# A change to a kernel

A Trainium2 kernel in raw Bass. Each change is traced through the code before it is run; then its result is given, and at the end why.

## The inputs

From the reference program:

~~~python
D_MODEL = 1024
BATCH = 1
SEQ = 256
DEPTH = 1
GRID_W = 64
CTX_LEN = 256
MIX_W = D_MODEL
F_GROUPS = 4
F_DIM = D_MODEL // 8
FOURIER_W = F_GROUPS * F_DIM
GDN_HEADS = 4
GDN_DK = D_MODEL // 8
GDN_DV = D_MODEL // 8
QK_W = GDN_HEADS * GDN_DK
V_W = GDN_HEADS * GDN_DV
IN_W = FOURIER_W + 2 * QK_W + 2 * V_W + 4 * GDN_HEADS
SHORT_CONV = 3
CHUNK = 64
D_FF = ((8 * D_MODEL // 3 + 127) // 128) * 128
EPS = 1e-6
DEPTH_2 = 2
Q_BLOCK = 128
ROPE_BASE = 10000.0
RET_HEADS = 4
RET_DK = 128
RET_DV = 256
RET_QK = RET_HEADS * RET_DK
RET_V = RET_HEADS * RET_DV
LRU_WIDTH = D_MODEL
LRU_BLOCKS = 8
LRU_BW = LRU_WIDTH // LRU_BLOCKS
CONV_W = 4
LRU_C = 8.0
FOX_HEADS = 8
FOX_DH = 128
FOX_W = FOX_HEADS * FOX_DH
D_FF_2 = 4 * D_MODEL
N_BRANCH = 3
SPLITS = (RET_QK, RET_QK, RET_V, RET_V, LRU_WIDTH, LRU_WIDTH, FOX_W, FOX_W, FOX_W, FOX_HEADS, N_BRANCH * D_MODEL)
D_IN = 2 * RET_QK + 2 * RET_V + 2 * LRU_WIDTH + 3 * FOX_W + FOX_HEADS + N_BRANCH * D_MODEL
def setup_inputs(seed=0):
    out = dict(first_inputs(seed))
    for name, value in second_inputs(seed + 1).items():
        if name != "x":
            out[name + "_2"] = value
    return out
def setup_inputs(seed=0):
    import zlib
    import numpy as np
    out = dict(_drawn_inputs(seed))
    spreads = {}
    factors = {'c_ctx': 3.913, 'conv_b_2': 3.066, 'lru_b_a_2': 38.095, 'lru_b_x_2': 8.0, 'ctx': 2.678}
    for name, (base, spread) in spreads.items():
        noise = np.random.default_rng([zlib.crc32(name.encode()), seed]).standard_normal(out[name].shape)
        drawn = base * np.exp(spread * noise) if base else spread * noise
        out[name] = jnp.asarray(drawn.astype(out[name].dtype))
    for name, factor in factors.items():
        out[name] = (out[name] * factor).astype(out[name].dtype)
    return out
~~~

## The kernel

This version passes the check below. Parts that the changes do not touch are left out, as marked.

~~~python
import math
from contextlib import ExitStack
import numpy as np
import concourse.bass as bass
from concourse import mybir
P = 128
D = 1024
KT = D // P
T = 256
TT = T // P
EPS = 1e-6
CH = 2048
# ... lines 13 to 15 left out
GRID_W = 64
ROWS = T // GRID_W
HEADS = 4
MLP_B = 4096 // P
LRU_C = 8.0
N_Q, N_KV, N_UZ = 0, 2, 6
N_OUT1, N_UP, N_DOWN = 10, 14, 36
N_LAYER = 47
(L_FQK, L_FV, L_RQK, L_RV, L_LX, L_RG, L_FOXO, L_LY, L_LRU, L_G2, L_RETO, L_G0, L_LRUO, L_G1, L_WOUT, L_MLP) = (
    0, 8, 12, 16, 20, 24, 28, 32, 36, 37, 41, 45, 49, 53, 57, 61)
# ... lines 26 to 28 left out
LAYER_CH = 93
# ... lines 30 to 48 left out
C_ID, C_TRIU, C_ONES, C_OMEAN = 0, 128, 256, 384
N_COMMON = 512
A_TRIL, A_STR, A_LVL, A_CC, A_SC, A_CL, A_SL = 0, 128, 384, 384 + 14 * 128, 384 + 15 * 128, 384 + 16 * 128, 384 + 16 * 128 + 512
# ... lines 52 to 54 left out
N_CU = max(N_CA, N_CB)
# ... lines 56 to 64 left out
def build_program(nc, io, layers=LAYERS):
    f32, f32r = mybir.dt.float32, mybir.dt.float32r
    ALU, ACT, AX = mybir.AluOpType, mybir.ActivationFunctionType, mybir.AxisListType.X
# ... lines 68 to 71 left out
    with ctx:
# ... lines 73 to 90 left out
        F = [room(8192) for _ in range(4)]
# ... lines 92 to 98 left out
        cu = new("consts_stage", [P, N_CU])
# ... lines 100 to 114 left out
        sm = new("smalls", [P, 12, 32])
        room((64 - place[0]) % 256)
        A = [room(8192) for _ in range(7)]
        assert (A[0] - F[0]) % 256 == 0
        print_left = 229344 - place[0]
        ident, triu, ones, omean = (cc[:, o:o + P] for o in (C_ID, C_TRIU, C_ONES, C_OMEAN))
        ps = ctx.enter_context(nc.psum_tensor("ps", [P, 8, 512], f32))
        sems = {}
        def S(name):
            if name not in sems:
                sems[name] = ctx.enter_context(nc.semaphore(name))
            return sems[name]
# ... lines 127 to 129 left out
        class Order:
            def __init__(self, eng, name):
                self.eng, self.sem, self.n = eng, S(name), 0
            def mark(self, ins):
                ins.then_inc(self.sem, 1)
                self.n = self.n + 1
# ... lines 136 to 138 left out
        def bc(ap, n):
            ap = ap.unsqueeze(len(ap.shape))
            return ap.to_broadcast(list(ap.shape[:-1]) + [n])
        def bmid(ap, n):
            ap = ap.unsqueeze(1)
            return ap.to_broadcast([ap.shape[0], n, ap.shape[2]])
        def flat(ap):
            s = ap.shape
            return ap if len(s) == 2 else ap.rearrange("p a b -> p (a b)") if len(s) == 3 else ap.rearrange("p a b c -> p (a b c)")
# ... lines 148 to 153 left out
        uz = at("uz", [P, 8, T], A[3])
        y_kv = at("y_kv", [P, 8, 2, T], A[4])
        y_q = at("y_q", [P, 4, T], A[6])
        th_kv = at("th_kv", [P, 8, 2, T], A[0])
        th_q = at("th_q", [P, 4, T], A[0] + 16384)
        k_tok = at("k_tok", [P, 4, 4, P], F[0])
        v_tok = at("v_tok", [P, 4, 4, P], F[1])
        q_tok = at("q_tok", [P, 2, 4, P], F[2])
        sq_kq = at("sq_kq", [P, 16, P], A[0])
        sq_q = at("sq_q", [P, 8, P], A[1])
        kT = at("kT", [P, 4, 4, P], A[1])
        qT = at("qT", [P, 2, 4, P], F[2] + 4096)
        attnT = at("attnT", [P, 2, 2, 4, P], A[2])
        U = at("U", [P, 2, 4, 4, P], A[4])
        Bm = at("Bm", [P, 4, 4, P], A[0])
# ... lines 169 to 171 left out
        X = at("X", [P, 4, 4, 64], F[3])
        dec = at("dec", [P, 2, 4, P], F[3])
        dem = at("dem", [P, 2, 4, P], F[3] + 4096)
        St = at("state", [P, 2, 4, P], A[0])
        o_tok = at("o_tok", [P, 2, 4, P], A[0] + 4096)
# ... lines 177 to 203 left out
        s01 = at("s01", [P, 2 * KT, T], A[0])
# ... lines 205 to 214 left out
        fox_s = at("fox_s", [P, 8, 384], A[4])
# ... lines 216 to 222 stand in the diff
            return o if o <= L_LRU else o - 1
        LAYER_J = 80
# ... lines 225 to 260 left out
        def _(pe):
            mm, tr = nc.tensor.matmul, nc.tensor.transpose
# ... lines 263 to 274 left out
            def feat_chunk(wp, bank, s, ready=None):
# ... lines 276 to 321 left out
            def job(fn, n0, j0, count, s, strict=False):
                def four(i, m):
                    for c in range(m):
                        begin(i + (n0 + c), i + (j0 + c), strict and isinstance(i, int) and i + c == 0)
                        fn((n0 + c) % 2, (j0 + c) % 2, s).then_inc(S("chunk_done"), 1)
                if count >= 8:
                    if strict:
                        four(0, 4)
                        with pe.Fori(1, count // 4) as i:
                            four(i * 4, 4)
                    else:
                        with pe.Fori(0, count // 4) as i:
                            four(i * 4, 4)
                    if count % 4:
                        four(count // 4 * 4, count % 4)
                else:
                    four(0, count)
# ... lines 339 to 351 left out
                    last.then_inc(S("norm_ms"), 1)
# ... lines 353 to 359 stand in the diff
                first, n, bank = [x for x in ADA_BATCH if x[0] <= i < x[0] + x[1]][0]
                j = i - first
                for c in range(2):
                    pe.wait_ge(S(f"ada_loaded{c}"), 16 * (i + 1))
                    for k in range(KT):
                        strip = k % 4 * 32
                        last = mm(ps[strip:strip + 32, bank, c * T:(c + 1) * T], cs_wide[:, k, 32 - 3 * j:64 - 3 * j],
                                  ada_raw[:, c, k * T:(k + 1) * T], start=j == 0 and c == 0 and k < 4,
                                  stop=j == n - 1 and k >= 4, skip_group_check=True)
                    last.then_inc(S("ada_used"), 1)
            def ada_tr(b):
                first, n, bank = ADA_BATCH[b]
                r = 0 if 2 * first + ADA_FIRST < 24 else 2
                pe.wait_ge(S("ada_rows"), b + 1)
                for c in range(4):
                    last = mm(ps[:, bank, c * 8:c * 8 + n], rows[:, c * P:(c + 1) * P], sel[:, r:r + 3 * n - 2:3], start=True, stop=True)
                last.then_inc(S("ada_cols"), 1)
# ... lines 377 to 407 left out
            for c in range(4):
# ... lines 409 to 421 left out
                feat_chunk(n % 2, bank, 0).then_inc(S("chunk_done"), 1)
# ... lines 423 to 455 stand in the diff
            for t in range(4):
                mm(ps[:, 7, t * 8:t * 8 + 4], triu, g_[:, t, 0:4], start=True, stop=True)
                mm(ps[:, 7, t * 8 + 4:t * 8 + 8], tril, g_[:, t, 4:8], start=True, stop=True)
                last = mm(ps[:, 7, 32 + t * 8:32 + t * 8 + 8], ones, g_[:, t, :], start=True, stop=True)
# ... lines 460 to 468 stand in the diff
                    bank = MAT_BANK[e % 2]
                    if e > 1:
                        pe.wait_ge(S("mat_ev"), e - 1)
                    for h in range(HEADS):
                        mm(ps[:, bank, h * P:(h + 1) * P], kT[:, t, h, :], kT[:, t, h, :], start=True, stop=True)
                    if t >= 2:
                        for h in range(HEADS):
                            mm(ps[:, bank + 1, h * P:(h + 1) * P], kT[:, t, h, :], qT[:, t - 2, h, :], start=True, stop=True)
                    for h in range(HEADS):
                        col = d * 4 + h
# ... lines 479 to 486 stand in the diff
                    pcol, rcol = (0, 1) if d == 0 else (1, 0)
                    def half(ap, which):
                        return ap.rearrange("p (g two s) -> p g two s", two=2, s=size)[:, :, which, :]
                    if lvl == 6:
# ... lines 491 to 504 left out
                    for g in range(4):
                        if lvl > 0:
                            pe.wait_ge(S("inv_u"), d * 28 + (lvl - 1) * 4 + g + 1)
                        for h in range(HEADS):
                            for r in (0, 64):
# ... lines 510 to 519 stand in the diff
                        for h in range(HEADS):
# ... lines 521 to 524 left out
                    for g in range(4):
                        pe.wait_ge(S("inv_t"), d * 20 + (lvl - 1) * 4 + g + 1)
                        for h in range(HEADS):
                            for r in (0, 64):
                                last = mm(ps[r:r + 64, 4 + g, h * 64:(h + 1) * 64], Tm[r:r + 64, g, h, :],
# ... lines 530 to 535 stand in the diff
                    e = st * 2 + d
                    t = (st if d == 0 else [1, 0, 3, 2][st])
                    if st > 0:
                        pe.wait_ge(S("scan_s"), e - 1)
                    for h in range(HEADS):
                        last = mm(ps[:, 4 + d, h * P:(h + 1) * P], kT[:, t, h, :], St[:, d, h, :], start=True, stop=True)
                    if t >= 2:
                        if st == 3:
                            pe.wait_ge(S("scan_o"), 2 * (d + 1))
# ... lines 545 to 551 stand in the diff
                    pe.wait_ge(S("scan_r"), e + 1)
# ... lines 553 to 559 stand in the diff
                    pe.wait_ge(S("scan_v"), e + 1)
                    for h in range(HEADS):
                        last = mm(ps[:, 4 + d, h * P:(h + 1) * P], k_tok[:, t, h, :], v2[:, d, h, :], start=True, stop=True)
                    if st >= 2:
                        pe.wait_ge(S("scan_o"), (st - 2) * 4 + d * 1 + 1)
# ... lines 565 to 573 stand in the diff
            for g in range(4):
# ... lines 575 to 598 left out
            pe.wait_ge(S("evicted"), J_OUT1)
            for c in range(4):
                begin(N_OUT1 + c, None)
                feat_chunk((N_OUT1 + c) % 2, c, 1).then_inc(S("chunk_done"), 1)
# ... lines 603 to 612 stand in the diff
                    pe.wait_ge(S("lo_ready"), i + (N_UP + c + 1))
                    pe.wait_ge(S("evicted"), J_UP if first else i + (J_UP + c - 3))
# ... lines 615 to 621 left out
            down = [(i // FB, i % FB, N_DOWN + i // 16, i % 16) for i in range(KT * FB)]
# ... lines 623 to 630 stand in the diff
                    pe.wait_ge(S("evicted"), J_UP + 19)
                if o == 2 and k == 0:
                    pe.wait_ge(S("evicted"), J_DOWN)
# ... lines 634 to 639 left out
                elif o % 2 == 1 and k == FB - 1:
                    last.then_inc(S("down_done"), 1)
# ... lines 642 to 653 stand in the diff
                        more = {"ready": ready} if c == 0 and ready is not None else {}
                        fn((n0 + off + c) % 2, (j0 + JL(off) + c) % 2, src, **more).then_inc(S("chunk_done"), 1)
                        if c < len(after) and after[c]:
                            after[c]()
                nlf = sm[:, 1, 0:16].rearrange("p (t h) -> p t h", t=2)
                def ff_rows():
                    pe.wait_ge(S("sw_wide"), 2 + L)
                    pe.wait_ge(S("ff_h"), L + 1)
# ... lines 662 to 665 left out
                def cum():
# ... lines 667 to 669 left out
                    mm(ps[:, 7, 24:32], triu, nlf[:, 1, :], start=False, stop=True).then_inc(S("cum_mm"), 1)
# ... lines 671 to 726 left out
                def ret_tr():
# ... lines 728 to 730 left out
                    for b in range(8):
                        for t in range(2):
                            last = tr(ps[:, 4 + b // 2, b % 2 * T + t * P:b % 2 * T + t * P + P],
                                      o_[:, t, b // 2, b % 2 * P:b % 2 * P + P], ident)
# ... lines 735 to 741 stand in the diff
                group(tok_chunk, L_RV, 1, [None, lambda: fox_tr(0), lambda: fox_tr(4), fox_out])
                group(feat_chunk, L_LX, 1, [rope])
                group(feat_chunk, L_RG, 1, [ret_scores, None, None, ret_out])
                group(feat_chunk, L_FOXO, 0, ready=ar + 2)
# ... lines 746 to 750 left out
                for b in (4, 5, 6, 7, 0, 1, 2, 3, 8, 9, 10, 11, 12, 13, 14, 15):
                    if b == 2:
                        pe.wait_ge(S("evicted"), j0 + JL(L_LRU))
# ... lines 754 to 764 left out
                for c in range(4):
# ... lines 766 to 769 left out
                    else:
# ... lines 771 to 779 stand in the diff
                    if hf == 0:
                        begin(n, j)
                        mod_chunk(n % 2, j % 2, 1, 4 + 2 * L).then_inc(S("chunk_done"), 1)
                        job(feat_chunk, n + 1, j + 1, 3, 1)
# ... lines 784 to 788 left out
                    for c in range(8):
                        begin(n + 8 + c, None)
                        deep_chunk((n + 8 + c) % 2, c, hf, ready=all_ready if c == 0 else None).then_inc(S("chunk_done"), 1)
# ... lines 792 to 798 stand in the diff
            def prep(n, s4, s2, o=0):
# ... lines 800 to 809 left out
                act_(w_hi[:, s2, o:CH], raw[:, s4, o:CH], ACT.Copy).then_inc(S("hi_ready"), 1)
            def prep_halves(n):
                act.wait_ge(S(f"raw_loaded{n % RAW}"), n // RAW * 16 + 16)
                act.wait_ge(S("chunk_done"), n - 1)
                act_(w_hi[:, n % 2, 0:CH // 2], raw[:, n % RAW, 0:CH // 2], ACT.Copy).then_inc(S("half_hi"), 1)
# ... lines 815 to 818 left out
            def job(n0, j0, count, dst, func=ACT.Copy, scale=1.0, sl=slice(0, 512), hook=None):
                def four(i, m):
                    for c in range(m):
                        n = n0 + c + 2
                        if isinstance(i, int):
                            prep(i + n, (i + n) % RAW, (i + n) % 2)
                        else:
                            prep((i + n, i * (16 // RAW) + (n // RAW * 16 + 16)), n % RAW, n % 2)
                        if hook:
                            hook(i, c)
                        else:
                            evict(dst(i + c), (j0 + c) % 2, i + (n0 + c), func, scale, ps[:, (j0 + c) % 2, sl])
                looped = loop_part(n0, count)
                if looped:
                    with act.Fori(0, looped // 4) as i:
                        four(i * 4, 4)
                for r in range(looped, count, 4):
                    four(r, min(4, count - r))
# ... lines 837 to 863 left out
            def ada_rows(b):
                first, n, bank = ADA_BATCH[b]
                act.wait_ge(S("ada_used"), 2 * (first + n))
                if b >= 1:
                    act.wait_ge(S("ada_cols"), b)
                act_(rows[:, :], ps[:, bank, :], ACT.Copy).then_inc(S("ada_rows"), 1)
            def ada_out(b):
                first, n, bank = ADA_BATCH[b]
                m = ADA_FIRST + 2 * first
                act.wait_ge(S("ada_cols"), b + 1)
                act_(mod_raw[:, m // 24, m % 24 * 2:m % 24 * 2 + 4 * n].rearrange("p (j c) -> p j c", c=4),
                     ps[:, bank, 0:32].rearrange("p (c j) -> p j c", c=4)[:, 0:n, :], ACT.Copy).then_inc(S("ada_out"), 1)
# ... lines 876 to 889 left out
            for c in range(2):
# ... lines 891 to 895 left out
                act_(pre_q[:, 2 * c:2 * c + 2, 1:T + 1], ps[:, n % 2, :].rearrange("p (b t) -> p b t", b=2), ACT.Copy)\
                    .then_inc(S("evicted"), 1)
                if c == 0:
                    mod_hi(1, xc, None, act_hi[0])
            for c in range(4):
                n = N_KV + c
                prep(n + 2, (n + 2) % RAW, n % 2)
                if c == 0:
                    act.wait_ge(S("ab_rows_mm"), 1)
                    act_(ab_rows[:, :], ps[:, 7, :], ACT.Copy).then_inc(S("ab_rows"), 1)
                if c == 2:
                    act.wait_ge(S("ab_abs"), 1)
                    act_(sm[:, 2, :], sm[:, 2, :], ACT.Tanh, scale=0.5)
                    act_(sm[:, 3, :], sm[:, 3, :], ACT.Exp, scale=-1.0)
                    act_(sm[:, 4, 0:8], V("a_log", 8), ACT.Exp).then_inc(S("ab_act"), 1)
                act.wait_ge(S("chunk_done"), n + 1)
# ... lines 912 to 946 stand in the diff
                        if i < 16:
                            act_(flat(Uc[:, i % 4, :, :]), ps[:, 4 + i % 4, 0:T], ACT.Copy).then_inc(S("inv_u"), 1)
                        else:
# ... lines 950 to 956 stand in the diff
            act_(th_z[:, :, :], uz[:, 4:8, :], ACT.Tanh, scale=0.5).then_inc(S("z_tanh"), 1)
            act_(o_sq[:, :, :], o_tok[:, :, :, :].rearrange("p t h n -> p (t h) n"), ACT.Square).then_inc(S("o_sq"), 1)
            act.wait_ge(S("o_ss"), 1)
            act_(sm[:, 5, 0:8], sm[:, 5, 0:8], ACT.Sqrt, scale=1.0 / P, bias=eps[:, :]).then_inc(S("o_std"), 1)
            act.wait_ge(S("four_mm"), 1)
            act_(m1[:, :, :, :].rearrange("p (a g) m n -> p a (g m n)", a=2), ps[:, 4:6, :], ACT.Copy).then_inc(S("four_ev"), 1)
# ... lines 963 to 967 left out
            act_(yfd[:, 0:4, :].rearrange("p (a b) t -> p a (b t)", a=2), ps[:, 4:6, :], ACT.Copy).then_inc(S("split_src"), 1)
# ... lines 969 to 1003 left out
            def up_mid(i, c):
                act.wait_ge(S("evicted"), i + (J_UP + c - 1))
                act_(mid_hi1[:, bass.ds(i + (c - 2), 1), :], gm[:, c % 2:c % 2 + 1, :], ACT.Copy).then_inc(S("mid_hi"), 1)
# ... lines 1007 to 1018 left out
            for c in range(11):
# ... lines 1020 to 1030 stand in the diff
                while outs < 4 and (2 * outs * FB + 2 * FB - 1) // 16 == c:
                    done = ("down_done", outs + 1) if outs < 3 else ("chunk_done", n + 1)
# ... lines 1033 to 1036 left out
            for L in range(layers):
                n0, j0 = N_LAYER + L * LAYER_CH, J_LAYER + L * LAYER_J
                ns, sp_ = 5 + 4 * L, 4 * L
                if L == 0:
                    act.dma_start(cu[:, 0:N_CB], io["consts_b"]).then_inc(S("consts_b"), 16)
                norm_x(ns, x, a6, 5 + 8 * L)
                mod_hi(3 + 2 * L, a5, mod[:, 0:8], act_hi[1])
                def group(off, dst, after=(), n0=n0, j0=j0):
                    for c in range(4):
                        n = n0 + off + c
                        prep(n + 2, (n + 2) % RAW, n % 2)
                        evict(dst(c), (j0 + JL(off) + c) % 2, n)
                        if c < len(after) and after[c]:
                            after[c]()
                def to(t):
                    return lambda c: flat(t[:, 2 * c:2 * c + 2, :])
                def hi_of(e, src, hi):
                    return lambda: split(e, src, hi)
                def ff_h(hf):
                    for b in range(4 * hf, 4 * hf + 4):
                        ins = act_(a6[:, b, :], a5[:, b, :], ACT.Identity, bias=mod[:, b:b + 1])
                    if hf == 1:
                        ins.then_inc(S("ff_h"), 1)
                def lam_exp():
# ... lines 1061 to 1115 left out
                def lru_gates(bs):
                    for b in bs:
                        dst = s7 if b < 8 else s8
                        act_(dst[:, b % 8, :], ps[:, b // 2, b % 2 * T:b % 2 * T + T], ACT.Tanh, scale=0.5,
                             bias=gs[:, 3, b:b + 1] if b < 8 else sm[:, 4, b - 8:b - 7]).then_inc(S("lru_ev"), 1)
                def wout_hi(c):
                    act.wait_ge(S("gated"), 12 * L + 9 + c)
                    act_(act_hi[0][:, 2 * c:2 * c + 2, :], s0[:, 2 * c:2 * c + 2, :], ACT.Copy, scale=0.5).then_inc(S("wout_hi"), 1)
# ... lines 1124 to 1135 left out
                    act_(s6[:, :, :], s6[:, :, :], ACT.Sqrt).then_inc(S("lru_sqrt"), 1)
# ... lines 1137 to 1143 stand in the diff
                act.wait_ge(S("mods_done"), 4 + L)
                group(L_RV, lambda c: vtok_r[:, :, c * T:(c + 1) * T], [None, lambda: fox_tr(0), lambda: fox_tr(4), fox_out])
                group(L_LX, to(s8), [fox_split])
# ... lines 1147 to 1207 left out
        def _(dve):
            order = Order(dve, "dve_order")
            tt, ts, stt = nc.vector.tensor_tensor, nc.vector.tensor_scalar, nc.vector.scalar_tensor_tensor
            red = nc.vector.tensor_reduce
# ... lines 1212 to 1223 left out
            def job(n0, count, hook=None):
                def four(i, m):
                    for c in range(m):
                        n = n0 + c + 2
                        prep(i + n, n % RAW, n % 2)
                        if hook:
                            hook(i, c)
                looped = loop_part(n0, count)
                if looped:
                    with dve.Fori(0, looped // 4) as i:
                        four(i * 4, 4)
                for r in range(looped, count, 4):
                    four(r, min(4, count - r))
# ... lines 1237 to 1270 left out
            def residual(k, i, bank, tmp, g):
# ... lines 1272 to 1277 left out
                for q in range(4):
# ... lines 1279 to 1281 left out
                    for b in (2 * q, 2 * q + 1):
                        ins = stt(x[:, b, :], tmp[:, b, :], g[:, b:b + 1], x[:, b, :], ALU.mult, ALU.add)
# ... lines 1284 to 1342 left out
            def conv_kv(c):
                dve.wait_ge(S("evicted"), c + 3)
                for i in range(3):
                    for b in (2 * c, 2 * c + 1):
                        w = V("conv", 1, i * 12 + 4 + b)
                        y, src = y_kv[:, b, :, :], pre_kv[:, b, :, i:T + i]
                        ins = ts(y, src, w, None, ALU.mult) if i == 0 else stt(y, src, w, y, ALU.mult, ALU.add)
# ... lines 1350 to 1364 left out
            def decay_part():
# ... lines 1366 to 1369 left out
                tt(s32(1), s32(0), bmid(tneg, 4), ALU.mult).then_inc(S("g_ready"), 1)
            for c in range(4):
# ... lines 1372 to 1377 left out
                    ab_part()
# ... lines 1379 to 1410 stand in the diff
            dve.wait_ge(S("gc_mm"), 1)
# ... lines 1412 to 1416 left out
            ts(sm[:, 7, :], sm[:, 8, :], -1.0, None, ALU.mult).then_inc(S("gc_ev"), 1)
            dve.wait_ge(S("gc_ev"), 1)
            tril = cu[:, A_TRIL:A_TRIL + P]
            def mat_decay(d, t):
                e, cols = d * 4 + t, slice(t * 8 + d * 4, t * 8 + d * 4 + 4)
                dve.wait_ge(S("mat_mm"), e + 1)
                b6 = ps[:, MAT_BANK[e % 2] + 2, :].rearrange("p (h n) -> p h n", h=4)
                order(tt(dec[:, e % 2, :, :], b6, bc(sm[:, 6, cols], P), ALU.subtract))
                ts(dec[:, e % 2, :, :], dec[:, e % 2, :, :], 0.0, None, ALU.min).then_inc(S("dec_min"), 1)
# ... lines 1426 to 1442 stand in the diff
                    if t < 3:
# ... lines 1444 to 1446 left out
                for lvl in range(7):
# ... lines 1448 to 1452 left out
                    if lvl == 0:
                        dve.wait_ge(S("mat_ev"), 4 * (d + 1))
# ... lines 1455 to 1459 left out
                        for g in range(4):
                            dve.wait_ge(S("inv_x_mm"), d * 28 + g + 1)
                            order(tt(Tm[:, g, :, :], ps[:, 4 + g, 0:T].rearrange("p (h n) -> p h n", h=4), bmid(level(d), 4), ALU.mult))
                            order.mark(tt(Tm[:, g, :, :], bmid(identc, 4), Tm[:, g, :, :], ALU.subtract))
                            tt(Uc[:, g, :, :], bmid(identc, 4), Uc[:, g, :, :], ALU.subtract).then_inc(S("inv_u"), 1)
                        continue
                    if lvl == 6:
# ... lines 1467 to 1472 stand in the diff
                               -1.0, None, ALU.mult).then_inc(S("inv_u"), 1)
                        continue
                    for g in range(4):
                        if lvl == 1:
                            dve.wait_ge(S("inv_u"), d * 28 + g + 1)
                            dve.wait_ge(S("dve_order"), order.n)
                        dve.wait_ge(S("inv_x_mm"), d * 28 + lvl * 4 + g + 1)
                        tt(X[:, g, :, :], ps[:, 4 + g, 0:T].rearrange("p (h n) -> p h n", h=4), bmid(level(d), 4), ALU.mult)\
                            .then_inc(S("inv_x"), 1)
                    for g in range(4):
                        dve.wait_ge(S("inv_t_mm"), d * 20 + (lvl - 1) * 4 + g + 1)
                        Tg = half(Tm[:, g, :, :], pcol)
# ... lines 1485 to 1493 stand in the diff
                cols = lambda d: slice(tile(d) * 8 + d * 4, tile(d) * 8 + d * 4 + 4)
                b4 = lambda i: ps[:, i, :].rearrange("p (h n) -> p h n", h=4)
                for d in range(2):
                    dve.wait_ge(S("scan_p_mm"), st * 2 + d + 1)
                    order(tt(Rm[:, d, :, :], b4(4 + d), bc(sm[:, 7, cols(d)], P), ALU.mult))
                    tt(Rm[:, d, :, :], Rm[:, d, :, :], v_tok[:, tile(d), :, :], ALU.add).then_inc(S("scan_r"), 1)
# ... lines 1500 to 1506 left out
                for d in range(2):
                    dve.wait_ge(S("scan_w_mm"), st * 2 + d + 1)
# ... lines 1509 to 1564 left out
            def up_steps(i, c):
# ... lines 1566 to 1573 left out
                for at_, tap in enumerate((0, 1, 2, 3, 5, 6, 7, 8)):
                    src = gpad[:, s, tap // 3:tap // 3 + ROWS, tap % 3:tap % 3 + GRID_W]
# ... lines 1576 to 1578 left out
                    ins = stt(acc, src, w, acc, ALU.mult, ALU.add)
# ... lines 1580 to 1584 left out
                    if at_ in pieces:
# ... lines 1586 to 1588 left out
                        ins = tt(w_lo[:, w_slot, o], raw[:, r_slot, o], w_hi[:, w_slot, o].bitcast(f32), ALU.subtract)
# ... lines 1590 to 1611 left out
            def layer_vectors(L):
                v = lambda name, n=1, i=0: V(name, n, i, L)
                order(ts(sm[:, 6, 8:16], v("lam", 8), -1.0, None, ALU.mult))
                order(ts(sm[:, 6, 0:8], sm[:, 6, 8:16], 0.0, None, ALU.max))
                tt(sm[:, 3, 0:8], sm[:, 6, 8:16], v("lam", 8), ALU.max).then_inc(S("lam_abs"), 1)
                order(ts(gs[:, 3, :], v("b_a", 8), 0.5, None, ALU.mult))
# ... lines 1618 to 1624 stand in the diff
            job(N_DOWN, 9)
# ... lines 1626 to 1628 left out
            for L in range(layers):
                n0 = N_LAYER + L * LAYER_CH
                j0 = J_LAYER + L * LAYER_J
# ... lines 1632 to 1638 left out
                def lam():
                    dve.wait_ge(S("lam_exp"), L + 1)
# ... lines 1641 to 1643 left out
                def group(off, after=(), n0=n0):
                    for c in range(4):
                        n = n0 + off + c
                        prep(n + 2, (n + 2) % RAW, n % 2)
                        for f in (after[c] if c < len(after) else ()):
                            f()
# ... lines 1650 to 1698 left out
                def opened(t, u, signal=True):
                    def f():
# ... lines 1701 to 1703 left out
                        ins = stt(flat(t[:, o, :]), gate_t[u % 2], 1.0, flat(t[:, o, :]), ALU.add, ALU.mult)
# ... lines 1705 to 1729 left out
                def conv(tap, bs=range(8)):
                    def f():
# ... lines 1732 to 1735 left out
                        for b in bs:
                            w = v("conv_w", 1, tap * 8 + b)
                            if tap == 3:
                                ins = ts(s5[:, b, :], s8[:, b, :], w, v("conv_b", 1, b), ALU.mult, ALU.add)
# ... lines 1740 to 1850 left out
    triu = (i[:, None] <= i[None, :]).astype(np.float64)
# ... lines 1852 to 1860 left out
    for lvl in range(7):
        size = 1 << lvl
        group, second = i // (2 * size), i % (2 * size) >= size
# ... lines 1864 to 1877 left out
    inv = np.float32(10000.0) ** (-np.arange(half, dtype=np.float32) / np.float32(half))
# ... lines 1879 to 1908 left out
    for L in range(LAYERS):
# ... lines 1910 to 1933 left out
    for L in range(LAYERS):
# ... lines 1935 to 1946 left out
    for L in range(LAYERS):
# ... lines 1948 to 1965 left out
~~~

## The check

Each version is built for the chip and then run in the instruction-level simulator with its race detector on. The run must end, and the outputs must be finite and agree with the reference within bounds. A version can fail by a data race, a semaphore race, a deadlock, NaN or inf, wrong values, a read of memory that it has not written, or a refusal by the build. The simulator fills memory that was never written with NaN and refuses most reads of bytes that still belong to an earlier tile. The race detector takes semaphore waits and drains, with what follows from them, as order. Queue order serves between TensorE's matmuls and transposes, except in the row-tile case below; on another engine it does not order a compute instruction's write after an earlier compute instruction's read, whatever the distance. It also counts as data races, when nothing orders them, two engines on one PSUM bank and 32-partition quadrant, reads included; two matmuls from different row tiles of one tiling mode into one bank and quadrant; and two Pool instructions in which different Q7 cores both read or both write the same 16 partitions, the cores being counted from each operand's start partition. A wait on an engine's compute instruction covers its earlier compute instructions. Most reads of SBUF or PSUM bytes last written under another tensor's name are refused, padding included.

## Change 1, to the kernel above

~~~diff
--- before.py
+++ after.py
@@ -216,7 +216,8 @@
         fox_pt = at("fox_pt", [P, 8, 384], A[0])
         MAT_BANK = (4, 1)
         KV_BANK = (2, 0, 2, 5)
-        ADA_BATCH = ((0, 8, 4), (8, 5, 2), (13, 7, 0), (20, 6, 1), (26, 3, 2), (29, 3, 6))
+        KQ_BANK = (3, 5, 6, 7, 0, 1)
+        ADA_BATCH = ((0, 8, 4), (8, 8, 0), (16, 4, 0), (20, 8, 1), (28, 4, 6))
         J_OUT1, J_UP, J_DOWN = 10, 14, 36
         J_LAYER = 40
         def JL(o):
@@ -353,7 +354,7 @@
             def norm(k, sq):
                 for q in range(4):
                     norm_part(k, sq, q)
-            def keep_warm(n, bank=6):
+            def keep_warm(n, bank):
                 for _ in range(n):
                     mm(ps[:, bank, :], ident, cc[:, :], start=True, stop=True)
             def ada_mm(i):
@@ -423,33 +424,35 @@
                 ada_mm(2 + c)
             for c in range(4):
                 job(feat_chunk, N_UZ + c, N_UZ + c, 1, 1)
-                if c == 2:
-                    ada_tr(0)
-                ada_mm(6 + c)
-            ada_mm(10)
+                if c % 2 == 1:
+                    ada_mm(6 + c // 2)
+            pe.wait_ge(S("y_ready"), 1)
+            for g in range(6):
+                if g == 4:
+                    pe.wait_ge(S("evicted"), 10)
+                for h in range(HEADS):
+                    src = y_kv[:, h, g // 2, g % 2 * P:g % 2 * P + P] if g < 4 else y_q[:, h, (g - 4) * P:(g - 3) * P]
+                    last = tr(ps[:, KQ_BANK[g], h * P:(h + 1) * P], src, ident)
+                last.then_inc(S("kq_tr"), 1)
+            ada_tr(0)
             pe.wait_ge(S("ada_out"), 1)
-            pe.wait_ge(S("y_ready"), 1)
-            groups = [("k", t) for t in range(4)] + [("v", t) for t in range(4)] + [("q", t) for t in range(2)]
-            for g, (kind, t) in enumerate(groups):
-                if g >= 3:
-                    pe.wait_ge(S("tr_ev"), g - 2)
+            for t in range(4):
+                if t > 0:
+                    pe.wait_ge(S("v_ev"), t)
                 for h in range(HEADS):
-                    src = y_q[:, h, t * P:(t + 1) * P] if kind == "q" else \
-                        y_kv[:, h + (4 if kind == "v" else 0), t // 2, t % 2 * P:t % 2 * P + P]
-                    last = tr(ps[:, 4 + g % 3, h * P:(h + 1) * P], src, ident)
-                last.then_inc(S("tr_mm"), 1)
-            ada_mm(11)
-            ada_mm(12)
-            pe.wait_ge(S("kq_norm"), 1)
-            pe.wait_ge(S("tr_ev"), 10)
+                    last = tr(ps[:, 4, h * P:(h + 1) * P], y_kv[:, 4 + h, t // 2, t % 2 * P:t % 2 * P + P], ident)
+                last.then_inc(S("v_tr"), 1)
+                if t == 1:
+                    ada_mm(8)
             for g in range(6):
+                pe.wait_ge(S("kq_norm"), g + 1)
                 if g >= 3:
                     pe.wait_ge(S("trb_ev"), g - 2)
                 for h in range(HEADS):
                     src = k_tok[:, g, h, :] if g < 4 else q_tok[:, g - 4, h, :]
-                    last = tr(ps[:, 4 + g % 3, h * P:(h + 1) * P], src, ident)
+                    last = tr(ps[:, KQ_BANK[g % 3], h * P:(h + 1) * P], src, ident)
                 last.then_inc(S("trb_mm"), 1)
-            ada_tr(1)
+            ada_mm(9)
             pe.wait_ge(S("g_ready"), 1)
             g_ = sm[:, 1, :].rearrange("p (t c) -> p t c", t=4)
             tril = cu[:, A_TRIL:A_TRIL + P]
@@ -460,9 +463,7 @@
             last.then_inc(S("gc_mm"), 1)
             pe.wait_ge(S("trb_ev"), 6)
             pe.wait_ge(S("gc_ev"), 1)
-            pe.wait_ge(S("ada_out"), 2)
-            inv = 0
-            seen_ev = 0
+            pe.wait_ge(S("v_ev"), 4)
             for d in range(2):
                 for t in range(4):
                     e = d * 4 + t
@@ -479,8 +480,13 @@
                         last = mm(ps[:, bank + 2, h * P:(h + 1) * P], g_[:, t, col:col + 1].to_broadcast([P, P]),
                                   triu if d == 0 else tril, start=True, stop=True)
                     last.then_inc(S("mat_mm"), 1)
-                    if t >= 1:
-                        ada_mm(12 + 4 * d + t)
+                    if e in (1, 3, 5):
+                        ada_mm({1: 10, 3: 11, 5: 15}[e])
+                    if e == 6:
+                        ada_tr(1)
+                    if e == 7:
+                        pe.wait_ge(S("ada_out"), 2)
+                        ada_mm(16)
                 pe.wait_ge(S("mat_ev"), 4 * (d + 1))
                 for lvl in range(7):
                     size = 1 << lvl
@@ -510,10 +516,9 @@
                                 last = mm(ps[r:r + 64, 4 + g, h * 64:(h + 1) * 64], Bm[r:r + 64, g, h, r:r + 64],
                                           ident[r:r + 64, r:r + 64] if lvl == 0 else Tm[r:r + 64, g, h, :], start=True, stop=True)
                         last.then_inc(S("inv_x_mm"), 1)
+                    if lvl % 2 == 1:
+                        ada_mm((12, 17)[d] + lvl // 2)
                     if lvl == 0:
-                        if d == 1:
-                            ada_tr(2)
-                        ada_mm(16 + 4 * d)
                         continue
                     for g in range(4):
                         pe.wait_ge(S("inv_x"), d * 24 + (lvl - 1) * 4 + g + 1)
@@ -530,6 +535,7 @@
                                           ident[r:r + 64, r:r + 64], start=True, stop=True)
                         last.then_inc(S("inv_tr"), 1)
                 pe.wait_ge(S("inv_u"), d * 28 + 28)
+            ada_tr(2)
             pe.wait_ge(S("scan_init"), 1)
             for st in range(4):
                 for d in range(2):
@@ -545,7 +551,7 @@
                         for h in range(HEADS):
                             last = mm(ps[:, 6 + d, h * P:(h + 1) * P], qT[:, t - 2, h, :], St[:, d, h, :], start=True, stop=True)
                     last.then_inc(S("scan_p_mm"), 1)
-                ada_mm(21 + 2 * st)
+                ada_mm(20 + 2 * st)
                 for d in range(2):
                     e = st * 2 + d
                     t = (st if d == 0 else [1, 0, 3, 2][st])
@@ -553,7 +559,7 @@
                     for h in range(HEADS):
                         last = mm(ps[:, 4 + d, h * P:(h + 1) * P], U[:, d, t, h, :], Rm[:, d, h, :], start=True, stop=True)
                     last.then_inc(S("scan_w_mm"), 1)
-                ada_mm(22 + 2 * st)
+                ada_mm(21 + 2 * st)
                 for d in range(2):
                     e = st * 2 + d
                     t = (st if d == 0 else [1, 0, 3, 2][st])
@@ -565,9 +571,7 @@
                         for h in range(HEADS):
                             last = mm(ps[:, 6 + d, h * P:(h + 1) * P], attnT[:, d, t - 2, h, :], vn[:, d, h, :], start=True, stop=True)
                     last.then_inc(S("scan_s_mm"), 1)
-                if st == 2:
-                    ada_tr(3)
-            ada_tr(4)
+            ada_tr(3)
             pe.wait_ge(S("scan_s"), 8)
             CC, SC = cu[:, A_CC:A_CC + P], cu[:, A_SC:A_SC + P]
             pe.wait_ge(S("scan_o"), 8)
@@ -603,10 +607,10 @@
                 if c > 0:
                     norm_part(2, norm_sq1, c - 1)
             norm_part(2, norm_sq1, 3)
-            ada_mm(29)
-            ada_mm(30)
+            ada_mm(28)
+            keep_warm(3, 4)
             norm(3, norm_sq1)
-            ada_mm(31)
+            keep_warm(3, 4)
             def up(i, m):
                 for c in range(m):
                     first = isinstance(i, int) and i == 0
@@ -623,8 +627,8 @@
             down = down[0:16] + down[FB:32] + down[16:FB] + down[32:]
             for at_, (o, k, n, b) in enumerate(down):
                 first_of_chunk, last_of_chunk = at_ % 16 == 0, at_ % 16 == 15
-                if at_ == 48:
-                    ada_tr(5)
+                if at_ == 16:
+                    ada_mm(29)
                 if first_of_chunk:
                     pe.wait_ge(S("lo_ready"), n + 1)
                 if at_ == 0:
@@ -642,12 +646,17 @@
                 if o % 2 == 0 and o >= 2 and k == FB - 1:
                     norm_part(4, sq_down, o // 2 - 1)
             norm_part(4, sq_down, 3)
-            keep_warm(4)
+            ada_mm(30)
+            keep_warm(2, 0)
             for L in range(layers):
                 n0, j0 = N_LAYER + L * LAYER_CH, J_LAYER + L * LAYER_J
                 ns, ar = 5 + 4 * L, 2 + 8 * L
                 norm(ns, a6)
-                keep_warm(4)
+                if L == 0:
+                    ada_mm(31)
+                    keep_warm(2, 0)
+                else:
+                    keep_warm(4, 6)
                 def group(fn, off, src, after=(), ready=None, n0=n0, j0=j0):
                     for c in range(4):
                         begin(n0 + off + c, j0 + JL(off) + c)
@@ -735,7 +744,10 @@
                     last.then_inc(S("ret_tr"), 1)
                 begin(n0 + L_FQK, j0 + L_FQK)
                 mod_chunk((n0 + L_FQK) % 2, (j0 + L_FQK) % 2, 1, 3 + 2 * L).then_inc(S("chunk_done"), 1)
-                job(feat_chunk, n0 + L_FQK + 1, j0 + L_FQK + 1, 3, 1)
+                for c in range(1, 4):
+                    job(feat_chunk, n0 + L_FQK + c, j0 + L_FQK + c, 1, 1)
+                    if L == 0 and c == 1:
+                        ada_tr(4)
                 group(feat_chunk, L_FQK + 4, 1, [ff_rows, ff])
                 group(tok_chunk, L_FV, 1, [None, cum, lambda: fox_scores(0), lambda: fox_scores(4)])
                 group(feat_chunk, L_RQK, 1)
@@ -771,9 +783,9 @@
                         feat_chunk(n % 2, c, 0).then_inc(S("chunk_done"), 1)
                         norm_part(ns + 1, a6, c - 1)
                 norm_part(ns + 1, a6, 3)
-                keep_warm(4)
+                keep_warm(4, 6)
                 norm(ns + 2, a6)
-                keep_warm(4)
+                keep_warm(4, 6)
                 for hf in range(2):
                     n = n0 + L_MLP + 16 * hf
                     j = j0 + JL(L_MLP) + 8 * hf
@@ -792,7 +804,7 @@
                         if hf == 1 and c % 2 == 0 and c >= 2:
                             norm_part(ns + 3, a6, c // 2 - 1)
                 norm_part(ns + 3, a6, 3)
-                keep_warm(4)
+                keep_warm(4, 6)
         @block.scalar
         def _(act):
             act_ = nc.scalar.activation
@@ -912,35 +924,35 @@
                 bank = KV_BANK[c]
                 act_(pre_kv[:, 2 * c:2 * c + 2, :, 1:T + 1],
                      ps[:, bank:bank + 2, :].rearrange("p s (b t) -> p b s t", b=2), ACT.Copy).then_inc(S("evicted"), 1)
+            job(N_UZ, N_UZ, 1, lambda i: flat(uz[:, 2 * i:2 * i + 2, :]))
             act.wait_ge(S("conv"), 1)
             act_(th_kv[:, :, :, :], y_kv[:, :, :, :], ACT.Tanh, scale=0.5)
             act_(th_q[:, :, :], y_q[:, :, :], ACT.Tanh, scale=0.5).then_inc(S("conv_tanh"), 1)
-            job(N_UZ, N_UZ, 1, lambda i: flat(uz[:, 2 * i:2 * i + 2, :]))
             for c in range(1, 4):
                 job(N_UZ + c, N_UZ + c, 1, lambda i: flat(uz[:, 2 * (i + c):2 * (i + c) + 2, :]))
-                if c == 2:
-                    ada_rows(0)
-                if c == 3:
-                    ada_out(0)
-            act.wait_ge(S("tr_ev"), 10)
-            act_(sq_kq[:, :, :], k_tok[:, :, :, :].rearrange("p t h n -> p (t h) n"), ACT.Square)
-            act_(sq_q[:, :, :], q_tok[:, :, :, :].rearrange("p t h n -> p (t h) n"), ACT.Square).then_inc(S("kq_sq"), 1)
-            ada_rows(1)
+            ada_rows(0)
+            for g in range(6):
+                act.wait_ge(S("kq_tr"), g + 1)
+                dst = sq_kq[:, 4 * g:4 * g + 4, :] if g < 4 else sq_q[:, 4 * g - 16:4 * g - 12, :]
+                act_(flat(dst), ps[:, KQ_BANK[g], :], ACT.Square).then_inc(S("kq_sq"), 1)
+            ada_out(0)
             act.wait_ge(S("kq_ss"), 1)
             act_(sm[:, 5, 0:24], sm[:, 5, 0:24], ACT.Sqrt, scale=0.25, bias=eps[:, :]).then_inc(S("kq_std"), 1)
+            for t in range(4):
+                act.wait_ge(S("v_tr"), t + 1)
+                act_(flat(v_tok[:, t, :, :]), ps[:, 4, :], ACT.Copy, scale=0.5).then_inc(S("v_ev"), 1)
             for g in range(6):
                 act.wait_ge(S("trb_mm"), g + 1)
                 dst = kT[:, g, :, :] if g < 4 else qT[:, g - 4, :, :]
-                act_(flat(dst), ps[:, 4 + g % 3, :], ACT.Copy).then_inc(S("trb_ev"), 1)
-            ada_out(1)
+                act_(flat(dst), ps[:, KQ_BANK[g % 3], :], ACT.Copy).then_inc(S("trb_ev"), 1)
             act.wait_ge(S("gc_diff"), 1)
             act_(sm[:, 8:11, :], sm[:, 8:11, :], ACT.Exp).then_inc(S("gc_exp"), 1)
             for e in range(8):
                 act.wait_ge(S("dec_min"), e + 1)
                 act_(dec[:, e % 2, :, :], dec[:, e % 2, :, :], ACT.Exp).then_inc(S("dec_exp"), 1)
-                if e == 7:
-                    ada_rows(2)
-                    ada_out(2)
+                if e == 6:
+                    ada_rows(1)
+                    ada_out(1)
                 if e % 4 == 3:
                     for i in range(20):
                         act.wait_ge(S("inv_tr"), e // 4 * 20 + i + 1)
@@ -950,7 +962,7 @@
                             act_(U[0:64, e // 4, i % 4, :, 0:64], ps[0:64, 4 + i % 4, 0:T].rearrange("p (h n) -> p h n", h=4), ACT.Copy)
                             act_(U[64:P, e // 4, i % 4, :, 64:P], ps[64:P, 4 + i % 4, 0:T].rearrange("p (h n) -> p h n", h=4), ACT.Copy)\
                                 .then_inc(S("inv_u"), 1)
-            for b in (3, 4):
+            for b in (2, 3):
                 ada_rows(b)
                 ada_out(b)
             act.wait_ge(S("scan_o"), 8)
@@ -1020,11 +1032,7 @@
                 n = N_DOWN + c
                 if c < 9:
                     prep(n + 2, (n + 2) % RAW, n % 2)
-                if c == 1:
-                    ada_rows(5)
-                if c == 3:
-                    ada_out(5)
-                elif c == 9:
+                if c == 9:
                     sqrt_table()
                 elif c == 10:
                     prep(N_LAYER, N_LAYER % RAW, N_LAYER % 2)
@@ -1137,7 +1145,8 @@
                 def gelu():
                     act.wait_ge(S("gelu_in"), L + 1)
                     act_(s1[:, :, :], s1[:, :, :], ACT.Tanh, scale=math.sqrt(2.0 / math.pi)).then_inc(S("gelu_tanh"), 1)
-                group(L_FQK, to(s01), [None, lambda: ff_h(0), lambda: ff_h(1), lam_exp])
+                group(L_FQK, to(s01), [lambda: ada_rows(4) if L == 0 else None, lambda: ff_h(0),
+                                       lambda: [ff_h(1), ada_out(4) if L == 0 else None], lam_exp])
                 group(L_FQK + 4, lambda c: flat(s01[:, 8 + 2 * c:10 + 2 * c, :]), [ff_copy, None, ff_exp])
                 group(L_FV, lambda c: vtok_f[:, :, c * T:(c + 1) * T])
                 group(L_RQK, to(s6), [None, lambda: fox_exp(0), lambda: fox_exp(4)])
@@ -1379,32 +1388,27 @@
                 if c == 2:
                     decay_part()
             conv_kv(3)
+            job(N_UZ, 1)
             dve.wait_ge(S("conv_tanh"), 1)
             order(stt(flat(y_q[:, :, :]), flat(th_q[:, :, :]), 1.0, flat(y_q[:, :, :]), ALU.add, ALU.mult))
             stt(flat(y_kv[:, :, :, :]), flat(th_kv[:, :, :, :]), 1.0, flat(y_kv[:, :, :, :]), ALU.add, ALU.mult).then_inc(S("y_ready"), 1)
-            job(N_UZ, 1)
             job(N_UZ + 1, 3)
-            for g in range(10):
-                dve.wait_ge(S("tr_mm"), g + 1)
-                src = ps[:, 4 + g % 3, :]
-                if g < 4:
-                    ins = nc.vector.tensor_copy(flat(k_tok[:, g, :, :]), src)
-                elif g < 8:
-                    ins = ts(flat(v_tok[:, g - 4, :, :]), src, 0.5, None, ALU.mult)
+            for g in range(6):
+                dve.wait_ge(S("kq_sq"), g + 1)
+                src = sq_kq[:, 4 * g:4 * g + 4, :] if g < 4 else sq_q[:, 4 * g - 16:4 * g - 12, :]
+                ins = red(sm[:, 5, 4 * g:4 * g + 4], src, AX, ALU.add)
+                if g < 5:
+                    order.mark(ins)
                 else:
-                    ins = nc.vector.tensor_copy(flat(q_tok[:, g - 8, :, :]), src)
-                ins.then_inc(S("tr_ev"), 1)
-            dve.wait_ge(S("kq_sq"), 1)
-            order(red(sm[:, 5, 0:16], sq_kq[:, :, :], AX, ALU.add))
-            red(sm[:, 5, 16:24], sq_q[:, :, :], AX, ALU.add).then_inc(S("kq_ss"), 1)
+                    ins.then_inc(S("kq_ss"), 1)
             dve.wait_ge(S("kq_std"), 1)
             order(nc.vector.reciprocal(sm[:, 5, 0:24], sm[:, 5, 0:24]))
             order(ts(sm[:, 5, 0:16], sm[:, 5, 0:16], 0.5, None, ALU.mult))
             order(ts(sm[:, 5, 16:24], sm[:, 5, 16:24], 0.5 * P ** -0.5, None, ALU.mult))
-            k3 = k_tok[:, :, :, :].rearrange("p t h n -> p (t h) n")
-            q3 = q_tok[:, :, :, :].rearrange("p t h n -> p (t h) n")
-            order(tt(k3, k3, bc(sm[:, 5, 0:16], P), ALU.mult))
-            tt(q3, q3, bc(sm[:, 5, 16:24], P), ALU.mult).then_inc(S("kq_norm"), 1)
+            for g in range(6):
+                dst = k_tok[:, g, :, :] if g < 4 else q_tok[:, g - 4, :, :]
+                tt(dst, ps[:, KQ_BANK[g], :].rearrange("p (h n) -> p h n", h=4), bc(sm[:, 5, 4 * g:4 * g + 4], P), ALU.mult)\
+                    .then_inc(S("kq_norm"), 1)
             lvl_masks = cu[:, A_LVL:A_LVL + 14 * P].rearrange("p (l n) -> p l n", l=14)
             order(tt(lvl_masks[:, :, 0:64], lvl_masks[:, :, 0:64], lvl_masks[:, :, 64:P], ALU.add))
             order(tt(identc, ident[:, 0:64], ident[:, 64:P], ALU.add))
@@ -1426,17 +1430,16 @@
             def mat_tile(d, t):
                 e, cols = d * 4 + t, slice(t * 8 + d * 4, t * 8 + d * 4 + 4)
                 b4, b5 = (ps[:, MAT_BANK[e % 2] + i, :].rearrange("p (h n) -> p h n", h=4) for i in range(2))
-                dm, bt = dem[:, e % 2, :, :], Bm[:, t, :, :]
+                bt = Bm[:, t, :, :]
                 dve.wait_ge(S("dec_exp"), e + 1)
-                order(tt(dm, dec[:, e % 2, :, :], bmid(triu if d == 0 else tril, 4), ALU.mult))
-                order.mark(tt(bt, b4, dm, ALU.mult))
+                order.mark(tt(bt, b4, dec[:, e % 2, :, :], ALU.mult))
                 done = order.n
                 if t >= 2:
-                    order.mark(tt(attnT[:, d, t - 2, :, :], b5, dm, ALU.mult))
+                    at_ = attnT[:, d, t - 2, :, :]
+                    order(tt(at_, b5, dec[:, e % 2, :, :], ALU.mult))
+                    order.mark(tt(at_, at_, bmid(triu if d == 0 else tril, 4), ALU.mult))
                 dve.wait_ge(S("dve_order"), done)
-                order(tt(bt, bt, bc(sm[:, 2, cols], P), ALU.mult))
-                strict = cu[:, A_STR + d * P:A_STR + (d + 1) * P]
-                tt(bt, bt, bmid(strict, 4), ALU.mult).then_inc(S("mat_ev"), 1)
+                tt(bt, bt, bc(sm[:, 2, cols], P), ALU.mult).then_inc(S("mat_ev"), 1)
             for d in range(2):
                 mat_decay(d, 0)
                 for t in range(4):
@@ -1467,6 +1470,9 @@
                         for g in range(4):
                             dve.wait_ge(S("inv_x_mm"), d * 28 + 24 + g + 1)
                             nc.vector.tensor_copy(flat(X[hi:hi + 64, g, :, :]), ps[hi:hi + 64, 4 + g, 0:T]).then_inc(S("inv_x"), 1)
+                        if d == 1:
+                            order(nc.vector.memset(St[:, :, :, :], 0.0))
+                            nc.vector.memset(o_tok[:, :, :, :], 0.0).then_inc(S("scan_init"), 1)
                         for g in range(4):
                             dve.wait_ge(S("inv_u_mm"), d * 4 + g + 1)
                             ts(U[lo:lo + 64, d, g, :, hi:hi + 64], ps[lo:lo + 64, 4 + g, T:2 * T].rearrange("p (h n) -> p h n", h=4),
@@ -1485,9 +1491,8 @@
                         tt(Tg, Tg, ps[:, 4 + g, 0:P].rearrange("p (h g s) -> p h g s", h=4, s=size), ALU.subtract)\
                             .then_inc(S("inv_t"), 1)
                 dve.wait_ge(S("inv_u"), d * 28 + 28)
-            order(nc.vector.memset(St[:, :, :, :], 0.0))
-            nc.vector.memset(o_tok[:, :, :, :], 0.0).then_inc(S("scan_init"), 1)
             dve.wait_ge(S("scan_init"), 1)
+            dve.wait_ge(S("v_ev"), 4)
             oc = 0
             for st in range(4):
                 tile = lambda d: (st if d == 0 else [1, 0, 3, 2][st])
@@ -1618,7 +1623,7 @@
                 order(ts(sm[:, 4, 0:8], v("b_x", 8), 0.5, None, ALU.mult))
                 nc.vector.tensor_copy(sw_wide[:, :, 0:8], sw[:, SW_FF + L * 64:SW_FF + (L + 1) * 64].rearrange("p (k c) -> p k c", k=KT))\
                     .then_inc(S("sw_wide"), 1)
-                dve.wait_ge(S("ada_out"), 3 + 3 * L)
+                dve.wait_ge(S("ada_out"), 3 + 2 * L)
                 tt(mod[:, :], mod_raw[:, 1 + L, :], v("b_ada", 48), ALU.add).then_inc(S("mods_done"), 1)
                 dve.wait_ge(S("mods_done"), 4 + L)
                 order(stt(gs[:, 0, :], mod[:, 8:16], 1.0, v("g_pre_mix", KT), ALU.add, ALU.mult))
~~~

### Trace

1. Hunks in diff order.
   - Constants: `KQ_BANK = (3, 5, 6, 7, 0, 1)` is new; `ADA_BATCH` goes from six batches to five, on banks 4, 0, 0, 1, 6.
   - `keep_warm` takes an explicit bank.
   - PE attention front: `ada_mm(6)` and `ada_mm(7)` during the uz chunks; six k/q transposes into `KQ_BANK` (`kq_tr`); four v transposes in bank 4 (`v_tr`, `v_ev`); `ada_mm(8)` at t == 1; transposes back through `KQ_BANK[g % 3]`.
   - PE later: `ada_mm` and `ada_tr` move among the mat, inverse, scan, up, down and first-layer phases.
   - ACT: the uz job moves before `conv`; it squares from PSUM, evicts v, and moves `ada_rows`/`ada_out`.
   - DVE: sums per group, `kq_norm` straight from PSUM into `k_tok`/`q_tok`, `mat_tile` without `dem` and without the strict mask, `scan_init` earlier, `ada_out` threshold `3 + 2 * L`.

2. Batch arithmetic. The batches cover i = 0..7, 8..15, 16..19, 20..27, 28..31, which is 32 in all. `ada_rows(b)` waits for `ada_used` at 2 * (first + n): 16, 32, 40, 56, 64. Each `ada_mm` adds 2, so the targets match. Are all indices issued? 2..5 stay, then 6, 7, 8, 9; 10, 11, 15 at e = 1, 3, 5; 12, 13, 14 in the d = 0 levels; 16 at e = 7; 17, 18, 19 in the d = 1 levels; 20..27 in the scan; 28, 29, 30, 31. Indices 0 and 1 are not among the printed calls. Index 15 comes after 12..14 (e = 5 belongs to d = 1), so `j == n - 1` is still last. This closes.

3. Can moving the uz job deadlock? ACT now runs `job(N_UZ, ...)` before `act.wait_ge(S("conv"), 1)`. DVE runs `job(N_UZ, 1)` after `conv_kv(3)` and before `conv_tanh`. `conv_kv(3)` needs only `evicted` 6, reached in ACT's earlier KV loop. PE's chunk 6 depends on weights prepared in the KV loops (`prep(n + 2, ...)`), not on `conv_tanh`. No cycle appears in the printed lines. The bodies of `begin` and of DVE's `prep` are left out.

4. Bank ownership for the k/q transposes. PE waits for `y_ready`, which follows DVE's convolution, hence `evicted` 6 and the KV evictions from banks 2, 3, 0, 1, 5, 6. Banks 3, 5, 6 are then free. Bank 7 was copied by ACT into `ab_rows` before `conv_tanh`, and DVE's `ab_part` comes before `y_ready`, so it is covered too. Groups 4 and 5 use banks 0 and 1: `if g == 4: pe.wait_ge(S("evicted"), 10)` covers all uz evictions. The writes are ordered.

5. SBUF reuse. `sq_kq` sits at A[0], where `th_kv` was. ACT writes it after `kq_tr` 1, which follows `y_ready`, the end of DVE's reads of `th_kv` and `th_q`. `kT` at A[1] covers `sq_q`; it is written after `trb_mm`, which follows `kq_norm`, hence DVE's sums. `v_tok` at F[1] is now written by ACT after `v_tr`, itself after `y_ready`. These close.

6. Who reads the k/q banks, and until when? ACT squares them, group by group. DVE reads them again, after the square root and three small operations: `tt(dst, ps[:, KQ_BANK[g], :]...)`, incrementing `kq_norm` to g + 1. So bank 0, holding q tile 0, stays live until `kq_norm` reaches 5, and bank 1 until 6.

7. Does PE write bank 0 before that? The PE order after the transposes is `ada_tr(0)`, the wait `ada_out` 1, then v tiles in bank 4. At t = 0 there is no further wait. At t = 1: `pe.wait_ge(S("v_ev"), 1)`, four transposes into bank 4, then `ada_mm(8)`. For i = 8 the batch is (8, 8, 0): first = 8, j = 0, bank = 0. The body writes `ps[strip:strip + 32, bank, c * T:(c + 1) * T]` for strips 0, 32, 64, 96 and both halves, so all of bank 0 on every quadrant, with `start` on the first four of c = 0.

8. Which waits precede that write? Inside `ada_mm`, only `ada_loaded{c}` for the weights. On the PE queue, `v_ev` 1. ACT makes `v_ev` 1 after `kq_std`, which waits for `kq_ss`. So PE knows that DVE has finished its sums and ACT its squares. DVE's reads of the banks come after `kq_std`, on another branch: `dve.wait_ge(S("kq_std"), 1)`, reciprocal, two scales, then g = 0..5. PE's first `pe.wait_ge(S("kq_norm"), g + 1)` stands after the whole v loop, later than `ada_mm(8)`.

9. Could a hidden chain order them? The DMA queue that feeds `ada_loaded` is left out. It would have to hold back the load of piece 8 until DVE's fifth `kq_norm`; nothing printed does so, and `ada_mm(8)` precedes every PE wait on `kq_norm`. ACT's `v_ev` does not depend on `kq_norm` either: the eviction loop waits only for `v_tr`. Hence the write of bank 0 by PE and the read of bank 0 by DVE for g = 4 are unordered. The Trainium skill's PSUM page says that two engines on one bank and quadrant must be kept apart by a semaphore, by bank rather than by address. If PE wins, `q_tok[:, 0]` is built from modulation sums.

10. Remaining places, briefly. The transposes back use banks 3, 5, 6 for g = 0..2 after `kq_norm` g + 1, so each read of the bank precedes its rewrite; g >= 3 waits for `trb_ev`. `ada_mm(9)` follows `kq_norm` 6, so it is safe; only piece 8 is early.

11. Does dropping the strict mask on `Bm` change values? At each level below 6 the product with block-diagonal `Tm` (at level 0, with `ident`) is multiplied by `level(d)`, which picks the wanted off-diagonal blocks, and each such block depends only on the matching block of `Bm`. The lines for level 6 are partly left out. `dec` is capped by `min` 0 before the exponential, so the unmasked half stays finite. `attnT` still gets its triangular mask. No fault shows.

12. `ada_out` thresholds: three batches for layer 0 and five for layer 1 fit `3 + 2 * L` for L = 0, 1. `ada_tr(4)` and `ada_out(4)` sit in layer 0's first group, before layer 1's vectors can need them. `scan_init` is set before PE's scan wait. The new `tensor_tensor` operands take at most one PSUM input each, which VectorE allows.

13. Forecast: `ada_mm(8)` overwrites bank 0 with no order against DVE's `kq_norm` read of group 4. This holds on every schedule, since no printed semaphore links the two, and it comes early in the kernel. The detector should report a data race; the wrong q values would be a consequence.

Verdict before the run: it fails with a data race (chance of passing: 4 in 100).

### Result

The version failed with a data race.

~~~text
PsumBankConflict: PSUM bank conflict (core 0): DVE READ(ps) and the earlier PE WRITE(ps) both use PSUM bank 0, partitions 0-31, and nothing orders them: the earlier instruction is PE instruction #957 and engine DVE is only synchronized with PE instructions through #944.
Prior Instruction I-1787 :  PE Matmult out=[dt.float32@ps_set:[[4096, 32], [1, 256]]] in=[dt.float32@ada_raw_57_set+1024:[[4096, 128], [1, 256]], dt.float32@silu_c_wide_67_set+288:[[512, 128], [1, 32]]] start_tensor_calc=False stop_tensor_calc=False tile_size=(128, 32) tile_position=(0, 0) 
Current Instruction I-16599 : DVE TensorTensor out=[dt.float32@q_tok_87_set:[[1024, 128], [1, 512]]] in=[dt.float32@ps_set:[[4096, 128], [1, 512]], dt.float32@smalls_76_set+176:[[384, 128], [1, 4], [0, 128]]] op=AluOpType.mult  update:S[kq_norm]++1
~~~

## Trying a fix

Steps 7 to 9 found this fault: PE instruction #957 is `ada_mm(8)` writing bank 0, strip 0, while DVE's `q_tok` multiply reads it, synchronized only through PE #944. Moving piece 8 behind the transposes back puts it after PE's `kq_norm` 6 wait.

~~~diff
--- before.py
+++ after.py
@@ -443,6 +443,4 @@
                     last = tr(ps[:, 4, h * P:(h + 1) * P], y_kv[:, 4 + h, t // 2, t % 2 * P:t % 2 * P + P], ident)
                 last.then_inc(S("v_tr"), 1)
-                if t == 1:
-                    ada_mm(8)
             for g in range(6):
                 pe.wait_ge(S("kq_norm"), g + 1)
@@ -453,4 +451,5 @@
                     last = tr(ps[:, KQ_BANK[g % 3], h * P:(h + 1) * P], src, ident)
                 last.then_inc(S("trb_mm"), 1)
+            ada_mm(8)
             ada_mm(9)
             pe.wait_ge(S("g_ready"), 1)
~~~

PE now reaches piece 8 after waiting for `kq_norm` 6, so every DVE read of banks 0 and 1 precedes it. The pieces keep their order and count, no chunk lies between the two places, and `v_ev` does not depend on piece 8, so no new deadlock appears. The main risk is a second fault in the later moves of `ada_mm`, `keep_warm` or `scan_init`, which rest partly on left-out lines. Chance of passing: 77 in 100.

The patched version passed the check.

The run passed, so the move cures the fault: piece 8 now follows `kq_norm` 6. Group 4's read of bank 0 needs only `kq_norm` 5, so by the printed waits placing the piece at the end of `g == 4` in the same loop would also do; that was not run. What is given up is the interleaving of piece 8 with the v transposes; the other moves of the change stay. The patched version was not run on a chip.

## Why change 1 failed

The rule, from the check's text and the Trainium skill's PSUM page, is that two engines on one bank and quadrant need an order. Before the change the k/q transposes shared no bank with the pieces issued around them: they used banks 4 to 6, guarded by `tr_ev`, while pieces 8 to 12 went to bank 2.

A chip could be harmed too (not run there): if PE's write lands first, q tile 0 is overwritten; if the two overlap, by the skill page, colliding reads mostly return wrong data and `PSUM_COLLISION` is raised.

The trace in hindsight. Steps 6 to 9 decided it: the bank's lifetime, the early write and the missing chain all hold. Recounted: batches sum to 32, `ada_used` targets are 16, 32, 40, 56, 64, and `evicted` 10 is 2 + 4 + 4.

The left-out DMA queue of step 9 supplied no order, as the message shows. Steps 3 and 11 rested partly on left-out lines (`begin`, DVE's `prep`, level 6). The patched version keeps the moved uz job and the dropped strict mask, so the doubts about deadlock and values are settled for the simulator.

To carry over. When a change leaves data in PSUM for a second, later reader, list every access by another engine to each such bank and quadrant that comes before a wait on that reader's semaphore, including interleaved side work whose bank comes from another table, and see what orders it against the read. A wait on a sibling branch (`v_ev` here) proves, of the other branch, only what precedes the fork.
